# Two-layer trunk: gated linear recurrence, then gated three-branch attention, with LayerNorm

A Trainium2 kernel in Tile, and a series of changes to it. Each change is traced through the code, then its result is given.

The kernel runs 256 tokens of width 2048 through a gated linear recurrence layer and then a layer of attention with a compressed, a selected and a window branch, each followed by an output projection, a scaled residual and LayerNorm. The fp32 operands of the projections are split by ScalarE and VectorE into a rounded part and a remainder (`hi`, `lo`), and TensorE adds three products per step in PSUM. Weights stream by DMA through the `wr`, `wh` and `wl` slots of `wts`, with extra slots in `wide` while that pool is open; activations live in the four-slot tags `ah`, `al`, `bh` and `bl` of `acts`. PSUM has two pools of four banks, `pj` for projections and `mx` for the rest. Tile derives all waits from the tiles that each instruction reads and writes, and pools opened and closed in turn reuse the same SBUF.

## The inputs

The reference program's inputs, by name, type and shape:

~~~text
x: float32 [1, 256, 2048]
positions: int32 [1, 256]
hgrn_lb_logits: float32 [1, 2048]
l0_w_in: float32 [2048, 8192]
l0_g_norm: float32 [2048]
l0_w_out: float32 [2048, 2048]
l0_ln_g: float32 [2048]
l0_ln_b: float32 [2048]
l1_w_in: float32 [2048, 7216]
l1_cmp_pos_k: float32 [32, 128]
l1_cmp_w1_k: float32 [4096, 256]
l1_cmp_w2_k: float32 [256, 128]
l1_cmp_pos_v: float32 [32, 128]
l1_cmp_w1_v: float32 [4096, 256]
l1_cmp_w2_v: float32 [256, 128]
l1_w_out: float32 [2048, 2048]
l1_ln_g: float32 [2048]
l1_ln_b: float32 [2048]
l2_w_in: float32 [2048, 4608]
l2_sinks: float32 [32]
l2_w_out: float32 [2048, 2048]
l2_ln_g: float32 [2048]
l2_ln_b: float32 [2048]
l3_w_in: float32 [2048, 8192]
l3_g_norm: float32 [2048]
l3_w_out: float32 [2048, 2048]
l3_ln_g: float32 [2048]
l3_ln_b: float32 [2048]
~~~

## The kernel

This version passes the check below.

~~~python
import math
from contextlib import ExitStack, nullcontext
import concourse.bass as bass
import concourse.tile as tile
from concourse import mybir
from concourse._compat import with_exitstack
F32 = mybir.dt.float32
F32R = mybir.dt.float32r
I32 = mybir.dt.int32
AF = mybir.ActivationFunctionType
OP = mybir.AluOpType
AX = mybir.AxisListType
PSUM = bass.MemoryType.PSUM
DRAM = bass.MemoryType.DRAM
D = 2048
S = 256
NT = S // 128
KT = D // 128
KG = KT // 4
DEPTH = 2
ALPHA = (2 * DEPTH) ** 0.25
LN_EPS = 1e-5
RMS_EPS = 1e-6
SCALE = 128.0 ** -0.5
NEG = -1.0e30
NB = S // 16 - 1
ORDER = list(range(7)) + list(range(14, 6, -1))
AHEAD = 300
WARM = 8
PT = 2
HOLD = 7
INV_FREQ = [1.0, 0.44036659598350525, 0.1939227432012558, 0.08539710193872452,
            0.03760603070259094, 0.016560440883040428, 0.007292664609849453,
            0.0032114461064338684, 0.0014142135623842478, 0.0006227724370546639,
            0.00027424818836152554, 0.00012076973507646471, 5.3182957344688475e-05,
            2.34199997066753e-05, 1.0313385246263351e-05, 4.541670477919979e-06]
TP1 = 6.28125
TP2 = 254.0 / 2 ** 17
TP3 = 2 * math.pi - TP1 - TP2
ROUND = 12582912.0
PAIRS = list(range(64)) + list(range(127, 63, -1))
C_Q, C_KC, C_VC, C_KS, C_VS, C_KW, C_VW, C_G, C_Z = (
    0, 2048, 2560, 3072, 3584, 4096, 4608, 5120, 5168)
@with_exitstack
def trunk(ctx, tc, a, out):
    nc = tc.nc
    pe, act, dve, pool = nc.tensor, nc.scalar, nc.vector, nc.gpsimd
    x = a["x"].rearrange("o s d -> (o s) d")
    xt = a["xT"].rearrange("(k p) s -> p k s", p=128)
    y = out.rearrange("o s d -> (o s) d")
    consts = ctx.enter_context(tc.tile_pool(name="consts", bufs=1))
    acts = ctx.enter_context(tc.tile_pool(name="acts", bufs=4))
    wts = ctx.enter_context(tc.tile_pool(name="wts", bufs=5, side="right"))
    pj = ctx.enter_context(tc.tile_pool(name="pj", bufs=4, space=PSUM))
    mx = ctx.enter_context(tc.tile_pool(name="mx", bufs=4, space=PSUM))
    dram = ctx.enter_context(tc.tile_pool(name="dram", bufs=1, space=DRAM))
    res1 = dram.tile([S, D], F32, name="res1")
    def pjb(shape):
        return pj.tile(shape, F32, name="pjb", tag="pjb")
    def mxb(shape):
        return mx.tile(shape, F32, name="mxb", tag="mxb")
    def split(hi, lo, src):
        act.activation(hi, src, AF.Copy)
        dve.tensor_tensor(lo, src, hi.bitcast(F32), op=OP.subtract)
    ident = consts.tile([128, 128], F32, name="ident")
    pool.memset(ident, 1.0)
    pool.affine_select(ident, ident, pattern=[[-1, 128]], compare_op=OP.is_equal, fill=0.0,
                       base=0, channel_multiplier=1)
    class Pair:
        def __init__(self, name):
            self.hi = [acts.tile([128, 4, S], F32R, name=name + "h") for _ in range(KG)]
            self.lo = [acts.tile([128, 4, S], F32R, name=name + "l") for _ in range(KG)]
        def put(self, g, t, src):
            c = slice(128 * t, 128 * (t + 1))
            split(self.hi[g][:, :, c], self.lo[g][:, :, c], src)
        def at(self, k, c):
            return self.hi[k // 4][:, k % 4, c], self.lo[k // 4][:, k % 4, c]
    def load(w, j, c0, n):
        raw = slot([128, 2, n], F32, "wr", 3, 1)
        nc.sync.dma_start(raw, w[256 * j:256 * (j + 1), c0:c0 + n].rearrange("(k p) n -> p k n", p=128))
        return raw
    def weights(w, j, c0, n):
        return parts(load(w, j, c0, n))
    wide = ExitStack()
    extra = [None]
    turn = {}
    def widen():
        extra[0] = wide.enter_context(tc.tile_pool(name="wide", bufs=3, side="right"))
    def narrow():
        wide.close()
        extra[0] = None
    widen()
    def slot(shape, dtype, name, n, more):
        turn[name] = i = (turn.get(name, -1) + 1) % (n + more)
        p, b = (extra[0], more) if extra[0] and i >= n else (wts, n)
        return p.tile(shape, dtype, name=name, tag=name, bufs=b)
    def parts(raw):
        hi = slot(list(raw.shape), F32R, "wh", 5, 3)
        lo = slot(list(raw.shape), F32R, "wl", 5, 3)
        with tc.high_priority(AHEAD):
            split(hi, lo, raw)
        return hi, lo
    def tok_step(ps, xs, k, t, wh, wl):
        xh, xl = xs.at(k, slice(128 * t, 128 * (t + 1)))
        pe.matmul(ps, xh, wh, start=(k == 0), stop=False)
        pe.matmul(ps, xh, wl, start=False, stop=False)
        pe.matmul(ps, xl, wh, start=False, stop=(k == KT - 1))
    def project(xs, w, c0, also=None, n=512):
        ps = [pjb([128, n]) for _ in range(NT)]
        for j in range(KT // 2):
            hi, lo = weights(w, j, c0, n)
            for kk in range(2):
                for t in range(NT):
                    tok_step(ps[t], xs, 2 * j + kk, t, hi[:, kk], lo[:, kk])
            if also:
                also(j)
        return ps
    def project_by_tile(xs, w, c0, after, behind=None, halve=False):
        ws = [weights(w, j, c0, 512) for j in range(KT // 2)]
        for t in range(NT):
            n = 256 if halve and t == NT - 1 else 512
            ps = []
            for c in range(0, 512, n):
                ps.append(pjb([128, n]))
                for k in range(KT):
                    hi, lo = ws[k // 2]
                    with tc.issue_after(behind) if behind and k >= HOLD else nullcontext():
                        tok_step(ps[-1], xs, k, t, hi[:, k % 2, c:c + n], lo[:, k % 2, c:c + n])
            behind = after(t, ps if len(ps) > 1 else ps[0])
        return behind
    def project_t(xs, w, c0, before=None):
        ps = [pjb([128, 2, S]) for _ in range(2)]
        for j in range(KT // 2):
            hi, lo = before(j) if before else weights(w, j, c0, 512)
            for kk in range(2):
                k = 2 * j + kk
                xh, xl = xs.at(k, slice(0, S))
                for b in range(4):
                    o = ps[b // 2][:, b % 2]
                    c = slice(128 * b, 128 * (b + 1))
                    pe.matmul(o, hi[:, kk, c], xh, start=(k == 0 and b % 2 == 0), stop=False,
                              skip_group_check=True)
                    pe.matmul(o, hi[:, kk, c], xl, start=False, stop=False, skip_group_check=True)
                    pe.matmul(o, lo[:, kk, c], xh, start=False, stop=(k == KT - 1),
                              skip_group_check=True)
        return ps
    def transposed(src):
        ps = mxb([128, 4, 128])
        for i in range(4):
            last[0] = pe.transpose(ps[:, i], src[:, i], ident).ins
        return ps
    last = [None]
    layer0 = ExitStack()
    masks0 = layer0.enter_context(tc.tile_pool(name="masks0", bufs=1))
    halves = consts.tile([128, 16], F32, name="halves")
    ones = masks0.tile([128, 128], F32R, name="ones")
    own = masks0.tile([128, 128], I32, name="own")
    first = masks0.tile([128, 64], I32, name="first")
    lvl = masks0.tile([128, 6, NT, 64], I32, name="lvl")
    tri = consts.tile([128, NT, 128], F32, name="tri")
    cmask = consts.tile([128, NT, 16], F32, name="cmask")
    lb = consts.tile([128, KT], F32, name="lb")
    oml = consts.tile([128, KT], F32, name="oml")
    cc = consts.tile([128, NT, 32], F32, name="cc")
    ss = consts.tile([128, NT, 32], F32, name="ss")
    g0c = consts.tile([128, KT], F32, name="g0c")
    b0c = consts.tile([128, KT], F32, name="b0c")
    def rsqrt(o, v):
        pool.tensor_tensor(o, v, halves[:, :v.shape[1]], op=OP.pow)
    def columns(p, src):
        r = p.tile([KT, 128], F32, name="rows")
        nc.gpsimd.dma_start(r, src)
        ps = mxb([128, KT])
        pe.transpose(ps, r, ident[:KT, :KT])
        return ps
    def masks(p):
        pool.memset(halves, -0.5)
        act.activation(ones, ident, AF.Identity, bias=1.0, scale=0.0)
        dve.tensor_copy(own, ident)
        dve.tensor_copy(first, ident.rearrange("p (b r) -> p b r", r=2)[:, :, 0])
        lvf = p.tile([128, 6, NT, 64], F32, name="lvf")
        pool.memset(lvf, 1.0)
        for i in range(6):
            m = 2 << i
            for t in range(NT):
                v = lvf[:, i, t].rearrange("p (b j) -> p b j", j=m)
                pool.affine_select(v, v, pattern=[[-2 * m, 64 // m], [0, m]], compare_op=OP.is_ge, fill=0.0,
                                   base=-m * t, channel_multiplier=1)
                pool.affine_select(v, v, pattern=[[2 * m, 64 // m], [0, m]], compare_op=OP.is_ge, fill=0.0,
                                   base=m - 1 + m * t, channel_multiplier=-1)
        dve.tensor_copy(lvl, lvf)
        lt = p.tile([128, 3, KT], F32, name="lt")
        dve.tensor_copy(lt[:, 0], columns(p, a["hgrn_lb_logits"].rearrange("l (h d) -> (l h) d", d=128)))
        dve.tensor_tensor(lt[:, 1], lt[:, 0], lt[:, 0], op=OP.subtract)
        act.activation(lt[:, 1], lt[:, 1], AF.Exp)
        dve.reciprocal(lt[:, 2], lt[:, 1])
        dve.tensor_tensor(lt[:, 2], lt[:, 1], lt[:, 2], op=OP.mult)
        dve.tensor_tensor(lb, lt[:, 2], lt[:, 2], op=OP.subtract)
        dve.tensor_scalar(oml, lb, -1.0, 1.0, op0=OP.mult, op1=OP.add)
    def tables(p):
        dve.tensor_copy(g0c, columns(p, a["l0_ln_g"].rearrange("(k d) -> k d", d=128)))
        dve.tensor_copy(b0c, columns(p, a["l0_ln_b"].rearrange("(k d) -> k d", d=128)))
        ti = p.tile([128, NT], I32, name="ti")
        pool.iota(ti, pattern=[[0, NT]], base=0, channel_multiplier=1)
        dve.tensor_scalar(ti[:, 1:2], ti[:, 1:2], 126, None, op0=OP.bitwise_xor)
        tp = p.tile([128, NT], F32, name="tp")
        dve.tensor_copy(tp, ti)
        dve.tensor_scalar(tp[:, 1:2], tp[:, 1:2], 128.0, None, op0=OP.add)
        tr = p.tile([128, NT, 128], I32, name="tr")
        pool.iota(tr[:, 0], pattern=[[1, 128]], base=0, channel_multiplier=0)
        pool.iota(tr[:, 1].rearrange("p (b j) -> p b j", j=2), pattern=[[-2, 64], [1, 2]], base=254,
                  channel_multiplier=0)
        trf = p.tile([128, NT, 128], F32, name="trf")
        dve.tensor_copy(trf, tr)
        last = p.tile([128, 16], F32, name="last")
        for i, n in enumerate(ORDER + [10 ** 6]):
            pool.memset(last[:, i:i + 1], 16.0 * n + 31.0)
        for t in range(NT):
            dve.tensor_scalar(tri[:, t], trf[:, t], tp[:, t:t + 1], NEG, op0=OP.is_gt, op1=OP.mult)
            dve.tensor_scalar(cmask[:, t], last, tp[:, t:t + 1], NEG, op0=OP.is_gt, op1=OP.mult)
        pi = p.tile([128, NT], I32, name="pi")
        nc.gpsimd.dma_start(pi, a["positions"].rearrange("o (t p) -> p (o t)", p=128))
        pf = p.tile([128, NT], F32, name="pf")
        dve.tensor_copy(pf, pi)
        fr = p.tile([128, 16], F32, name="fr")
        for i, f in enumerate(INV_FREQ):
            pool.memset(fr[:, i:i + 1], f)
        ang = p.tile([128, NT, 16], F32, name="ang")
        kr = p.tile([128, NT, 16], F32, name="kr")
        sn = p.tile([128, NT, 16], F32, name="sn")
        for t in range(NT):
            dve.tensor_scalar(ang[:, t], fr, pf[:, t:t + 1], None, op0=OP.mult)
        dve.tensor_scalar(kr, ang, 1.0 / (2 * math.pi), ROUND, op0=OP.mult, op1=OP.add)
        dve.tensor_scalar(kr, kr, ROUND, None, op0=OP.subtract)
        for c in (TP1, TP2, TP3):
            dve.scalar_tensor_tensor(ang, kr, -c, ang, op0=OP.mult, op1=OP.add)
        dve.tensor_scalar(ang, ang, 3.1415925, -3.1415925, op0=OP.min, op1=OP.max)
        act.activation(ss[:, :, 16:32], ang, AF.Sin)
        act.activation(sn, ang, AF.Sin, scale=0.5)
        dve.tensor_scalar(ss[:, :, 0:16], ss[:, :, 16:32], -1.0, None, op0=OP.mult)
        dve.tensor_tensor(sn, sn, sn, op=OP.mult)
        for c in (0, 16):
            dve.tensor_scalar(cc[:, :, c:c + 16], sn, -2.0, 1.0, op0=OP.mult, op1=OP.add)
    w0 = a["l0_w_in"]
    xT = Pair("a")
    with tc.tile_pool(name="start", bufs=4) as start:
        idle = start.tile([128, 128], F32, name="idle", bufs=1)
        dve.memset(idle, 0.0)
        ps = mxb([128, 128])
        for _ in range(WARM):
            pe.matmul(ps, idle, idle, start=True, stop=True)
        loaded = {}
        def fetch(j):
            xr = start.tile([128, 2, S], F32, name="xr")
            raw = slot([128, 2, 512], F32, "wr", 3, 1)
            for c in (slice(0, 1), slice(1, 2)) if j < 2 else (slice(0, 2),):
                nc.sync.dma_start(xr[:, c], xt[:, 2 * j:2 * j + 2][:, c])
                nc.sync.dma_start(raw[:, c], w0[256 * j:256 * (j + 1), D:D + 512].rearrange(
                    "(k p) n -> p k n", p=128)[:, c])
            loaded[j] = xr, raw
        def before(j):
            if j == 0:
                fetch(0)
                fetch(1)
            if j + 2 < KT // 2:
                fetch(j + 2)
            xr, raw = loaded.pop(j)
            hi, lo = slot([128, 2, 512], F32R, "wh", 5, 3), slot([128, 2, 512], F32R, "wl", 5, 3)
            xh, xl = (v[j // 2][:, 2 * (j % 2):2 * (j % 2) + 2] for v in (xT.hi, xT.lo))
            for c in (slice(0, 1), slice(1, 2)) if j < 2 else (slice(0, 2),):
                split(xh[:, c], xl[:, c], xr[:, c])
                split(hi[:, c], lo[:, c], raw[:, c])
            return hi, lo
        forget = project_t(xT, w0, D, before=before)
    with tc.tile_pool(name="setup", bufs=1) as setup:
        masks(setup)
    oT = Pair("b")
    def recurrence(g, m0, ad, pf, pq):
        f = m0.tile([128, 4, S], F32, name="f")
        kf = m0.tile([128, 4, S], F32, name="kf")
        q0 = m0.tile([128, 4, S], F32, name="q0")
        qf = m0.tile([128, 4, S], F32, name="qf")
        for i in range(2):
            act.activation(f[:, 2 * i:2 * i + 2], pf[i], AF.Sigmoid)
            act.activation(kf[:, 2 * i:2 * i + 2], pf[i], AF.Sigmoid, scale=-1.0)
        for i in range(2):
            act.activation(q0[:, 2 * i:2 * i + 2], pq[i], AF.Copy)
        for h in range(4):
            n = 4 * g + h
            dve.tensor_scalar(f[:, h], f[:, h], oml[:, n:n + 1], lb[:, n:n + 1], op0=OP.mult, op1=OP.add)
            dve.tensor_scalar(kf[:, h], kf[:, h], oml[:, n:n + 1], None, op0=OP.mult)
        dve.tensor_tensor(qf, q0, f, op=OP.mult)
        to = ad.rearrange("p t h s -> p h t s")
        for i in range(3):
            if i < 2:
                qv, kv = (v[:, 2 * i:2 * i + 2].rearrange("p h s -> p (h s)") for v in (q0, kf))
            else:
                qv, kv = (v.rearrange("p h (b r) -> p (h b) r", r=2)[:, :, r] for v, r in ((qf, 1), (kf, 0)))
            pr = m0.tile([128, 512], F32, name="pr", bufs=2)
            hi, lo = (m0.tile([128, 512], F32R, name=n, bufs=2) for n in ("prh", "prl"))
            dve.tensor_tensor(pr, qv, kv, op=OP.mult)
            split(hi, lo, pr)
            ps = mxb([128, 512])
            pe.matmul(ps, ones, hi, start=True, stop=False)
            pe.matmul(ps, ones, lo, start=False, stop=True)
            if i < 2:
                for h in range(2):
                    dve.copy_predicated(to[:, 2 * i + h], own[:, None, :].to_broadcast([128, NT, 128]),
                                        ps.rearrange("p (h t s) -> p h t s", t=NT, s=128)[:, h])
            else:
                dve.copy_predicated(
                    ad.rearrange("p t h (b r) -> p h t b r", r=2)[:, :, :, :, 1],
                    first[:, None, None, :].to_broadcast([128, 4, NT, 64]),
                    ps.rearrange("p (h t b) -> p h t b", t=NT, b=64))
        fm = f.rearrange("p h s -> p (h s)")
        for i in range(7):
            m = 1 << i
            n = 4 * S // (2 * m)
            fv = fm.rearrange("p (b r) -> p b r", r=2)
            if i < 1:
                qv = qf.rearrange("p h (b r j) -> p (h b) r j", r=2, j=m)
                kv = kf.rearrange("p h (b r j) -> p (h b) r j", r=2, j=m)
                dve.tensor_tensor(qv[:, :, 1], qv[:, :, 1], fv[:, :, 0, None].to_broadcast([128, n, m]),
                                  op=OP.mult)
                dve.tensor_tensor(kv[:, :, 0], kv[:, :, 0], fv[:, :, 1, None].to_broadcast([128, n, m]),
                                  op=OP.mult)
            else:
                nb = 64 // m
                qv = qf.rearrange("p h (t b r j) -> p h t b r j", t=NT, r=2, j=m)
                kv = kf.rearrange("p h (t b r j) -> p h t b r j", t=NT, r=2, j=m)
                ft = fm.rearrange("p (h t b r) -> p h t b r", h=4, t=NT, r=2)
                km = m0.tile([128, 4, nb, 2, m], F32, name="km", bufs=2)
                for t in range(NT):
                    act.activation(km[:, :, :, t], kv[:, :, t, :, t], AF.Copy)
                ps = mxb([128, 4, NT, nb, m])
                for h in range(4):
                    qh = qf[:, h]
                    later = bass.AP(tensor=qh.tensor, offset=qh.offset + m,
                                    ap=[qh.ap[0], [128 - m, NT], [2 * m, nb], [1, m]])
                    pe.matmul(ps[:, h], km[:, h].rearrange("p b r j -> p (b r j)"), later, start=True,
                              stop=True)
                for t in range(NT):
                    dve.copy_predicated(
                        ad[:, t].rearrange("p h (b r j) -> p h b r j", r=2, j=m)[:, :, :, 1 - t],
                        lvl[:, i - 1, t].rearrange("p (b j) -> p b j", j=m)[:, None].to_broadcast(
                            [128, 4, nb, m]), ps[:, :, t])
                    earlier = ft[:, :, t, :, t, None].to_broadcast([128, 4, nb, m])
                    later = ft[:, :, t, :, 1 - t, None].to_broadcast([128, 4, nb, m])
                    if i < 6 or t == 1:
                        dve.tensor_tensor(qv[:, :, t, :, 1 - t], qv[:, :, t, :, 1 - t], earlier, op=OP.mult)
                    if i < 6 or t == 0:
                        dve.tensor_tensor(kv[:, :, t, :, t], kv[:, :, t, :, t], later, op=OP.mult)
            if i < 6:
                fn = m0.tile([128, n], F32, name=f"f{i}")
                dve.tensor_tensor(fn, fv[:, :, 0], fv[:, :, 1], op=OP.mult)
                fm = fn
        ps = mxb([128, 4, 128])
        for h in range(4):
            pe.matmul(ps[:, h], kf[:, h, 0:128], qf[:, h, 128:256], start=True, stop=True)
        ao = m0.tile([128, 4, 128], F32, name="ao")
        act.activation(ao, ps, AF.Copy)
        return ao
    def gated(g, m0, ad, ao, v, gz):
        for t in range(NT):
            po = mxb([128, 4, 128])
            for h in range(4):
                c = slice(128 * h, 128 * (h + 1))
                if t:
                    pe.matmul(po[:, h], ao[:, h], v[:, 0, c], start=True, stop=False)
                pe.matmul(po[:, h], ad[:, t, h], v[:, t, c], start=not t, stop=True)
            sq = m0.tile([128, 4, 128], F32, name="sq")
            st = m0.tile([128, 3, 4], F32, name="st", bufs=2)
            act.activation(sq, po, AF.Square)
            dve.tensor_reduce(st[:, 0], sq, axis=AX.X, op=OP.add)
            dve.tensor_scalar(st[:, 1], st[:, 0], 1.0 / 128, RMS_EPS, op0=OP.mult, op1=OP.add)
            rsqrt(st[:, 2], st[:, 1])
            og = m0.tile([128, 4, 128], F32, name="og")
            for h in range(4):
                dve.scalar_tensor_tensor(og[:, h], po[:, h], st[:, 2, h:h + 1], gz[:, t, h], op0=OP.mult,
                                         op1=OP.mult)
            oT.put(g, t, transposed(og))
    with tc.tile_pool(name="m0", bufs=1) as m0:
        ad = m0.tile([128, NT, 4, 128], F32, name="ad")
        pool.memset(ad, 0.0)
        for g in range(4):
            c0 = 512 * g
            pf = project_t(xT, w0, D + c0) if g else forget
            pq = project_t(xT, w0, c0)
            ao = recurrence(g, m0, ad, pf, pq)
            pv = project(xT, w0, 2 * D + c0)
            v = m0.tile([128, NT, 512], F32, name="v")
            for t in range(NT):
                act.activation(v[:, t], pv[t], AF.Copy)
            gn = m0.tile([128, 512], F32, name="gn")
            nc.gpsimd.dma_start(gn, a["l0_g_norm"][None, c0:c0 + 512].to_broadcast([128, 512]))
            pz = project(xT, w0, 3 * D + c0)
            gz = m0.tile([128, NT, 4, 128], F32, name="gz")
            for t in range(NT):
                z = gz[:, t].rearrange("p h d -> p (h d)")
                act.activation(z, pz[t], AF.Silu)
                pool.tensor_tensor(z, z, gn, op=OP.mult)
            gated(g, m0, ad, ao, v, gz)
    layer0.close()
    with tc.tile_pool(name="more", bufs=1) as more:
        tables(more)
    def moments(p, hb, stats, t):
        mv = p.tile([128, 4], F32, name="mv")
        dve.bn_aggr(mv[:, 0:2], stats[:, t])
        dve.tensor_scalar(mv[:, 2:3], mv[:, 1:2], LN_EPS, None, op0=OP.add)
        rsqrt(mv[:, 3:4], mv[:, 2:3])
        return mv
    hT = Pair("a")
    with tc.tile_pool(name="n0", bufs=2) as n0:
        rows = []
        for name in ("l0_ln_g", "l0_ln_b"):
            r = n0.tile([128, D], F32, name=name, bufs=1)
            nc.gpsimd.dma_start(r, a[name][None, :].to_broadcast([128, D]))
            rows.append(r)
        hb = n0.tile([128, NT, D], F32, name="hb", bufs=1)
        stats = n0.tile([128, NT, 4, 6], F32, name="stats", bufs=1)
        for c in range(4):
            cs = slice(512 * c, 512 * (c + 1))
            xr = n0.tile([128, NT, 512], F32, name="xr")
            nc.gpsimd.dma_start(xr, x[:, cs].rearrange("(t p) d -> p t d", p=128))
            def residual(t, ps, c=c, cs=cs, xr=xr):
                dve.scalar_tensor_tensor(hb[:, t, cs], xr[:, t], ALPHA, ps, op0=OP.mult, op1=OP.add)
                dve.bn_stats(stats[:, t, c], hb[:, t, cs])
            def finish(t, ps):
                residual(t, ps)
                mv = moments(n0, hb, stats, t)
                for g in range(KG):
                    h = hb[:, t, 512 * g:512 * (g + 1)]
                    dve.tensor_scalar(h, h, mv[:, 0:1], mv[:, 3:4], op0=OP.subtract, op1=OP.mult)
                    ps = transposed(h.rearrange("p (k d) -> p k d", d=128))
                    h1 = n0.tile([128, 4, 128], F32, name="h1")
                    for k in range(4):
                        n = 4 * g + k
                        act.activation(h1[:, k], ps[:, k], AF.Identity, scale=g0c[:, n:n + 1],
                                       bias=b0c[:, n:n + 1])
                    hT.put(g, t, h1)
                done = last[0]
                for g in range(KG):
                    cs = slice(512 * g, 512 * (g + 1))
                    h = hb[:, t, cs]
                    pool.tensor_tensor(h, h, rows[0][:, cs], op=OP.mult)
                    pool.tensor_tensor(h, h, rows[1][:, cs], op=OP.add)
                nc.gpsimd.dma_start(res1[128 * t:128 * (t + 1), :], hb[:, t])
                return done
            if c < 3:
                for t, ps in enumerate(project(oT, a["l0_w_out"], 512 * c)):
                    residual(t, ps)
            else:
                normed = project_by_tile(oT, a["l0_w_out"], 512 * c, finish)
    w1 = a["l1_w_in"]
    oT = Pair("b")
    def split2(pair, at, src):
        split(pair[0][at], pair[1][at], src)
    def three(o, a, b, start, stop):
        pe.matmul(o, a[0], b[0], start=start, stop=False)
        pe.matmul(o, a[0], b[1], start=False, stop=False)
        pe.matmul(o, a[1], b[0], start=False, stop=stop)
    def rotary(p, t, ps):
        q = p.tile([128, 4, 128], F32, name="qr")
        act.activation(q, ps.rearrange("p (h d) -> p h d", d=128), AF.Copy)
        r = p.tile([128, 2, 4, 32], F32, name="rot", tag="rot", bufs=1)
        c = cc[:, t, None, :].to_broadcast([128, 4, 32])
        s = ss[:, t, None, :].to_broadcast([128, 4, 32])
        pool.tensor_tensor(r[:, 0], q[:, :, 0:32], c, op=OP.mult)
        pool.tensor_tensor(r[:, 1, :, 0:16], q[:, :, 16:32], s[:, :, 0:16], op=OP.mult)
        pool.tensor_tensor(r[:, 1, :, 16:32], q[:, :, 0:16], s[:, :, 16:32], op=OP.mult)
        pool.tensor_tensor(q[:, :, 0:32], r[:, 0], r[:, 1], op=OP.add)
        return q
    class Compression:
        def __init__(self, p, which):
            self.p, self.which = p, which
        def flatten(self, src):
            pos = self.p.tile([32, 128], F32, name="pos", tag="pos")
            nc.gpsimd.dma_start(pos, a["l1_cmp_pos_" + self.which])
            self.w2 = self.p.tile([128, 2, 128], F32, name="w2", bufs=2)
            nc.gpsimd.dma_start(self.w2, a["l1_cmp_w2_" + self.which].rearrange("(b p) n -> p b n", p=128))
            pp = mxb([128, 32])
            pe.transpose(pp, pos, ident[:32, :32])
            pT = self.p.tile([128, 32], F32, name="pT")
            dve.tensor_copy(pT, pp)
            self.fl = self.p.tile([128, 32, 2, 4 * NB], F32R, name="flat", bufs=2)
            c = src.rearrange("p g (c l) -> p l g c", l=16)
            for i in range(2):
                fl = self.p.tile([128, 16, 4, NB], F32, name="fl")
                for b0, n, c0 in (((0, 7, 0), (14, 1, 7), (7, 7, 9)), ((0, 7, 1), (7, 8, 8)))[i]:
                    w = 2 if c0 > 7 else 16
                    for k in range(0, 16, w):
                        o = fl[:, k:k + w, :, b0:b0 + n]
                        j = 16 - w - k
                        pool.tensor_tensor(o, c[:, j:j + w, :, c0:c0 + n],
                                          pT[:, 16 * i + k:16 * i + k + w, None, None]
                                          .to_broadcast([128, w, 4, n]), op=OP.add)
                ls = slice(16 * i, 16 * i + 16)
                split(self.fl[:, ls, 0], self.fl[:, ls, 1], fl.rearrange("p l g n -> p l (g n)"))
        def step(self, i):
            if i == 0:
                self.ps = mxb([8 * NB, 256])
            raw = slot([128, 4, 256], F32, "wr", 3, 1)
            nc.sync.dma_start(raw, a["l1_cmp_w1_" + self.which][512 * i:512 * (i + 1), :].rearrange(
                "(l p) n -> p l n", p=128))
            wh, wl = parts(raw)
            for k in range(4):
                l = 4 * i + k
                both = self.fl[:, l].rearrange("p i n -> p (i n)")
                pe.matmul(self.ps, both, wh[:, k], start=(l == 0), stop=False)
                pe.matmul(self.ps, both, wl[:, k], start=False, stop=(l == 31))
        def hidden(self):
            h = self.p.tile([8 * NB, 256], F32, name="hid", tag="rot")
            act.activation(h, self.ps, AF.Copy)
            ps = mxb([128, 2, 4 * NB])
            for b in range(2):
                pe.matmul(ps[:, b], h[:, 128 * b:128 * (b + 1)], fold, start=True, stop=True)
            hT = self.p.tile([128, 2, 64], F32, name="hidT", tag="pos")[:, :, 0:4 * NB]
            act.activation(hT, ps, AF.Silu)
            return hT
    def key_projection(c0, i, also=None):
        for t, ps in enumerate(project(hT, w1, c0, also)):
            o = 16 + 256 * t + 128 * i
            split2(keys, (slice(None), slice(None), slice(o, o + 128)), transposed(rotary(cp, t, ps)))
    def value_projection(c0, i, also=None):
        for t, ps in enumerate(project(hT, w1, c0, also)):
            split2(vals, (slice(None), t, i), ps)
    with tc.tile_pool(name="cmp", bufs=1) as cp:
        fold = cp.tile([8 * NB, 4 * NB], F32, name="fold")
        dve.tensor_tensor(fold, ident[:8 * NB, 0:4 * NB], ident[:8 * NB, 4 * NB:8 * NB], op=OP.add)
        xk = cp.tile([128, 4, S], F32, name="xk", tag="xk")
        def key_tile(t, ps):
            act.activation(xk[:, :, 128 * t:128 * (t + 1)], transposed(rotary(cp, t, ps)), AF.Copy)
        project_by_tile(hT, w1, C_KC, key_tile, normed)
        narrow()
        attention = ctx.enter_context(ExitStack())
        kv_pool = attention.enter_context(tc.tile_pool(name="kv", bufs=1, side="right"))
        keys = [kv_pool.tile([128, 4, 528], F32R, name=f"keys{i}") for i in range(2)]
        vals = [kv_pool.tile([128, NT, 2, 512], F32R, name=f"vals{i}") for i in range(2)]
        vcb = [kv_pool.tile([128, 512], F32R, name=f"vcb{i}") for i in range(2)]
        pcs = [kv_pool.tile([128, 2, 2, 64], F32R, name=f"pcs{i}") for i in range(NT)]
        for v in pcs:
            act.activation(v, ident[:, 0:1, None, None].to_broadcast([128, 2, 2, 64]), AF.Copy, scale=0.0)
        gates = kv_pool.tile([128, NT, 48], F32, name="gates")
        ck = Compression(cp, "k")
        ck.flatten(xk)
        xv = cp.tile([128, 4, S], F32, name="xv")
        for i, ps in enumerate(project_t(hT, w1, C_VC)):
            act.activation(xv[:, 2 * i:2 * i + 2], ps, AF.Copy)
        cv = Compression(cp, "v")
        cv.flatten(xv)
        key_projection(C_KS, 0, ck.step)
        h = ck.hidden()
        ps = mxb([128, 4, NB])
        for b in range(2):
            pe.matmul(ps, ck.w2[:, b], h[:, b].rearrange("p (g n) -> p g n", n=NB), start=(b == 0), stop=(b == 1))
        kb = cp.tile([128, 4, 16], F32, name="kb")
        pool.memset(kb, 0.0)
        act.activation(kb[:, :, 0:NB], ps, AF.Copy)
        split2(keys, (slice(None), slice(None), slice(0, 16)), kb)
        value_projection(C_VS, 0, cv.step)
        h = cv.hidden()
        hs = cp.tile([128, 2, 4, 8, 16], F32, name="hs", tag="xk")
        pool.memset(hs, 0.0)
        for b in range(2):
            dve.tensor_copy(hs[:, b, :, :, 0:NB], h[:, b].rearrange("p (g n) -> p g n", n=NB)[:, :, None, :]
                            .to_broadcast([128, 4, 8, NB]))
        ps = mxb([128, 4, 128])
        for n in range(4):
            for b in range(2):
                pe.matmul(ps[:, n], hs[:, b, n].rearrange("p r n -> p (r n)"), cv.w2[:, b],
                          start=(b == 0), stop=(b == 1))
        ps = ps.rearrange("p g d -> p (g d)")
        for i in range(2):
            r, o = (slice(64 * b, 64 * b + 64) for b in (i, 1 - i))
            l = slice(64 * i + 32, 64 * i + 64)
            act.activation(vcb[i][r], ps[r], AF.Copy)
            dve.tensor_tensor(vcb[i][l], ps[l], vcb[i][l].bitcast(F32), op=OP.subtract)
            act.activation(vcb[i][o], ident[o, 0:1].to_broadcast([64, 512]), AF.Copy, scale=0.0)
        key_projection(C_KW, 1)
        n = (512 + 48) // 2
        for t, ps in enumerate(project(hT, w1, C_VW, n=n)):
            split2(vals, (slice(None), t, 1, slice(0, n)), ps)
        for t, ps in enumerate(project(hT, w1, C_VW + n, n=n)):
            split2(vals, (slice(None), t, 1, slice(n, 512)), ps[:, 0:512 - n])
            act.activation(gates[:, t], ps[:, 512 - n:n], AF.Sigmoid)
    at = attention.enter_context(tc.tile_pool(name="at", bufs=2))
    def scores(g, t, q):
        qT = [at.tile([128, 4, 128], F32R, name=f"qT{i}") for i in range(2)]
        split2(qT, slice(None), transposed(q))
        n = t + 1
        ps = []
        for h0 in (0, 2):
            p = at.tile([128, 2, 16 + 256 * n], F32, name=f"p{t}")
            pw = p[:, :, 16:].rearrange("p h (j i s) -> p h j i s", i=2, s=128)
            ps.append((p, pw))
            for h in range(2):
                qh = [v[:, h0 + h] for v in qT]
                b = mxb([128, 16 + 256])
                three(b, qh, [v[:, g, 0:272] for v in keys], True, True)
                dve.tensor_tensor(p[:, h, 0:16], b[:, 0:16], cmask[:, t], op=OP.add)
                if t:
                    act.activation(p[:, h, 16:272], b[:, 16:272], AF.Copy)
                    b = mxb([128, 16 + 256])
                    three(b[:, 16:272], qh, [v[:, g, 272:528] for v in keys], True, True)
                dve.tensor_tensor(pw[:, h, t], b[:, 16:272].rearrange("p (i s) -> p i s", i=2),
                                  tri[:, t, None, :].to_broadcast([128, 2, 128]), op=OP.add)
            st = at.tile([128, 3, 3, 2], F32, name="st")
            top, total, fac = st[:, 0], st[:, 1], st[:, 2]
            dve.tensor_reduce(top[:, 0], p[:, :, 0:16], axis=AX.X, op=OP.max)
            for i in range(2):
                dve.tensor_reduce(top[:, 1 + i], pw[:, :, :, i], axis=AX.XY, op=OP.max)
            dve.tensor_scalar(top, top, -1.0e20, -SCALE, op0=OP.max, op1=OP.mult)
            for h in range(2):
                act.activation(p[:, h, 0:16], p[:, h, 0:16], AF.Exp, bias=top[:, 0, h:h + 1], scale=SCALE,
                               accum_out=total[:, 0, h:h + 1])
                for i in range(2):
                    act.activation(pw[:, h, :, i], pw[:, h, :, i], AF.Exp, bias=top[:, 1 + i, h:h + 1],
                                   scale=SCALE, accum_out=total[:, 1 + i, h:h + 1])
            dve.tensor_scalar(total, total, 1.0e-30, None, op0=OP.max)
            dve.reciprocal(fac, total)
            gs = gates[:, t].rearrange("p (i h) -> p i h", i=3)[:, :, 4 * g + h0:4 * g + h0 + 2]
            dve.tensor_tensor(fac, fac, gs, op=OP.mult)
            c = p[:, :, 0:16]
            dve.tensor_tensor(c, c, fac[:, 0, :, None].to_broadcast([128, 2, 16]), op=OP.mult)
            o = pcs[t][:, h0 // 2]
            act.activation(o.rearrange("p h (j n) -> p h j n", n=32)[:, :, :, 0:16],
                           c[:, :, None, :].to_broadcast([128, 2, 2, 16]), AF.Copy)
            dve.tensor_tensor(o[:, :, 16:32], c, o[:, :, 0:16].bitcast(F32), op=OP.subtract)
            for i in range(2):
                for j in range(n):
                    dve.tensor_tensor(pw[:, :, j, i], pw[:, :, j, i],
                                      fac[:, 1 + i, :, None].to_broadcast([128, 2, 128]), op=OP.mult)
        return ps
    def values(g, t, ps):
        b = mxb([128, 2, 128])
        for i in range(2):
            pe.transpose(b[:, i], pcs[t][:, i].rearrange("p h n -> p (h n)").bitcast(F32), ident)
        pc = at.tile([128, 2, 128], F32R, name="pc")
        act.activation(pc, b, AF.Copy)
        pt = []
        for j in range(t + 1):
            for i in range(2):
                b = mxb([128, 4, 128])
                for h in range(4):
                    pe.transpose(b[:, h], ps[h // 2][1][:, h % 2, j, i], ident)
                o = [at.tile([128, 4, 128], F32R, name=f"pt{k}", bufs=PT) for k in range(2)]
                split2(o, slice(None), b)
                pt.append((j, i, o))
        c = slice(128 * g, 128 * (g + 1))
        po = mxb([128, 4, 128])
        for n, (j, i, o) in enumerate(pt):
            three(po, [v[:, j, i, c] for v in vals], o, n == 0, (j, i) == (t, 1))
            for h in range(4) if n == 0 else ():
                pe.matmul(po[:, h], vcb[h % 2][:, c], pc[:, h // 2], start=False, stop=False,
                          skip_group_check=True)
        o = at.tile([128, 4, 128], F32, name="o", bufs=4)
        act.activation(o, po, AF.Copy)
        return o
    def query(g):
        pq = project(hT, w1, C_Q + 512 * g)
        q = [rotary(at, t, pq[t]) for t in range(NT)]
        ps = [scores(g, t, q[t]) for t in range(NT)]
        return [values(g, t, ps[t]) for t in range(NT)]
    def gate(g, os):
        for i, ps in enumerate(project_t(hT, w1, C_Z + 512 * g)):
            zT = at.tile([128, 2, S], F32, name="zT", bufs=1)
            act.activation(zT, ps, AF.Silu)
            for t in range(NT):
                o = os[t][:, 2 * i:2 * i + 2]
                dve.tensor_tensor(o, o, zT[:, :, 128 * t:128 * (t + 1)], op=OP.mult)
        for t in range(NT):
            oT.put(g, t, os[t])
    gate(0, query(0))
    gate(1, query(1))
    os2, os3 = query(2), query(3)
    gate(2, os2)
    gate(3, os3)
    attention.close()
    n1 = ctx.enter_context(tc.tile_pool(name="n1", bufs=2))
    hb = n1.tile([128, NT, D], F32, name="hb", bufs=1)
    stats = n1.tile([128, NT, 8, 6], F32, name="stats", bufs=1)
    def row(name):
        r = n1.tile([128, D], F32, name=name, bufs=1)
        nc.sync.dma_start(r, a[name][None, :].to_broadcast([128, D]))
        return r
    for c in range(4):
        cs = slice(512 * c, 512 * (c + 1))
        xr = n1.tile([128, NT, 512], F32, name="xr")
        def fetch(j, cs=cs, xr=xr):
            if j == 3:
                nc.sync.dma_start(xr, res1[:, cs].rearrange("(t p) d -> p t d", p=128))
        def residual(t, ps, c=c, xr=xr, parts=range(2)):
            n = ps.shape[1] // len(parts)
            for i, u in enumerate(parts):
                h = hb[:, t, 512 * c + 256 * u:512 * c + 256 * (u + 1)]
                dve.scalar_tensor_tensor(h, xr[:, t, 256 * u:256 * (u + 1)], ALPHA, ps[:, n * i:n * (i + 1)],
                                         op0=OP.mult, op1=OP.add)
                dve.bn_stats(stats[:, t, 2 * c + u], h)
        def finish(t, ps):
            if t:
                for u in range(2):
                    residual(t, ps[u], parts=(u,))
            else:
                residual(t, ps)
            mv = moments(n1, hb, stats, t)
            with tc.manual_schedule(engines={mybir.EngineType.DVE}):
                for g, half in ((0, 0), (0, 1), (1, 0), (1, 1), (2, 0), (2, 1), (3, 0), (3, 1)):
                    gs = slice(512 * g, 512 * (g + 1))
                    h = hb[:, t, gs]
                    if half == 0:
                        dve.scalar_tensor_tensor(h, h, mv[:, 0:1], g1[:, gs], op0=OP.subtract, op1=OP.mult)
                        continue
                    if g < 2:
                        act.activation(h, h, AF.Copy, scale=mv[:, 3:4])
                        pool.tensor_tensor(h, h, b1[:, gs], op=OP.add)
                    else:
                        dve.scalar_tensor_tensor(h, h, mv[:, 3:4], b1[:, gs], op0=OP.mult, op1=OP.add)
                    nc.sync.dma_start(y[128 * t:128 * (t + 1), gs], h)
        if c < 3:
            for t, ps in enumerate(project(oT, a["l1_w_out"], 512 * c, fetch)):
                residual(t, ps)
            if c == 1:
                widen()
                g1, b1 = row("l1_ln_g"), row("l1_ln_b")
        else:
            fetch(3)
            project_by_tile(oT, a["l1_w_out"], 512 * c, finish, halve=True)
    wide.close()
_INS = ["x", "xT", "positions", "hgrn_lb_logits", "l0_w_in", "l0_g_norm", "l0_w_out", "l0_ln_g", "l0_ln_b",
        "l1_w_in", "l1_cmp_pos_k", "l1_cmp_w1_k", "l1_cmp_w2_k", "l1_cmp_pos_v", "l1_cmp_w1_v",
        "l1_cmp_w2_v", "l1_w_out", "l1_ln_g", "l1_ln_b"]
def kernel(**inputs):
    import numpy as np
    import concourse.bacc as bacc
    from concourse.bass_utils import run_bass_kernel_spmd
    def reorder(v, axis):
        shape = v.shape
        v = v.reshape(shape[:axis] + (S // 2, 2) + shape[axis + 1:])
        return np.take(v, PAIRS, axis=axis).reshape(shape)
    nc = bacc.Bacc("TRN2", target_bir_lowering=False, num_devices=1)
    arrays, args = {}, {}
    for name in _INS:
        v = np.asarray(inputs["x" if name == "xT" else name])
        if name in ("x", "xT", "positions"):
            v = reorder(v, 1)
        v = np.ascontiguousarray(v[0].T if name == "xT" else v)
        arrays[f"in_{name}_dram"] = v
        args[name] = nc.dram_tensor(f"in_{name}_dram", v.shape, mybir.dt.from_np(v.dtype),
                                    kind="ExternalInput").ap()
    out = nc.dram_tensor("out_0_dram", (1, S, D), F32, kind="ExternalOutput").ap()
    with tile.TileContext(nc, schedule_with_timeline_sim=True) as tc:
        trunk(tc, args, out)
    r = run_bass_kernel_spmd(nc, [arrays], core_ids=[0])
    return reorder(np.asarray(r.results[0]["out_0_dram"]), 1)
~~~

## The check

Each version is built for the chip and then run in the instruction-level simulator with its race detector on. The run must end, and the outputs must be finite and agree with the reference within bounds. A version can fail by a data race (a PSUM bank conflict among them), a semaphore race, a deadlock, NaN or inf, wrong values, a read of memory that it has not written, or a refusal by the build. The simulator fills memory that was never written with NaN and refuses most reads of bytes that still belong to an earlier tile. Tile gives a tile its slot at its first write; tiles of one tag take their slots in the order in which the code first writes them, while other ready work may be reordered; a deadlock over slots is found when the kernel is built.

## Change 1, to the kernel above

~~~diff
--- before.py
+++ after.py
@@ -685,16 +685,14 @@
         return r
     for c in range(4):
         cs = slice(512 * c, 512 * (c + 1))
-        xr = n1.tile([128, NT, 512], F32, name="xr")
-        def fetch(j, cs=cs, xr=xr):
+        def fetch(j, cs=cs):
             if j == 3:
-                nc.sync.dma_start(xr, res1[:, cs].rearrange("(t p) d -> p t d", p=128))
-        def residual(t, ps, c=c, xr=xr, parts=range(2)):
+                nc.sync.dma_start(hb[:, :, cs], res1[:, cs].rearrange("(t p) d -> p t d", p=128))
+        def residual(t, ps, c=c, parts=range(2)):
             n = ps.shape[1] // len(parts)
             for i, u in enumerate(parts):
                 h = hb[:, t, 512 * c + 256 * u:512 * c + 256 * (u + 1)]
-                dve.scalar_tensor_tensor(h, xr[:, t, 256 * u:256 * (u + 1)], ALPHA, ps[:, n * i:n * (i + 1)],
-                                         op0=OP.mult, op1=OP.add)
+                dve.scalar_tensor_tensor(h, h, ALPHA, ps[:, n * i:n * (i + 1)], op0=OP.mult, op1=OP.add)
                 dve.bn_stats(stats[:, t, 2 * c + u], h)
         def finish(t, ps):
             if t:
~~~

The change drops the xr tile of the second layer's output projection; fetch loads res1 straight into hb[:, :, cs], and residual scales and adds in place there. Two things are to be checked: whether every slice h of hb is filled by fetch before residual reads it, and whether scalar_tensor_tensor gives the right result with h as both input and output.

`project` calls `fetch` as `also` for `j` from 0 to 7, and at `j == 3` it issues `nc.sync.dma_start(hb[:, :, cs], ...)`, 512 columns for both token tiles. For `c == 3`, `fetch(3)` stands before `project_by_tile`. `residual` runs only on what `project` returned, or from `finish`, so every read is traced after its load. It reads 256 columns at `512 * c + 256 * u` for `u` 0 and 1: exactly the loaded bytes, and Tile makes the read wait for the DMA. The four blocks are disjoint, so no later load touches a finished one.

`h` is first input and output; the second input, `ps`, is the one operand in PSUM. The Trainium skill (VectorE: DVE Perf Modes) places the overlap hazard in a single-source op whose ports stream two halves and whose output partially overlaps its input. Here there are two tensor inputs and the overlap is exact: each element is read, scaled by `ALPHA`, summed and written back to its own place. `bn_stats` then reads the finished `h`.

Verdict: it passes the check.

Result: the version passed the check.

## Change 2, to the kernel above

This one passes the check and is taken as given; some later changes start from it.

~~~diff
--- before.py
+++ after.py
@@ -144,6 +144,79 @@
                     pe.matmul(o, lo[:, kk, c], xh, start=False, stop=(k == KT - 1),
                               skip_group_check=True)
         return ps
+    class Sums:
+        def __init__(self, p, pair):
+            self.pair = pair
+            self.hi, self.lo = ([acts.tile([128, KT // 2, 128], F32R, name=n) for _ in range(4)]
+                                for n in ("ah", "al"))
+            for m in range(2):
+                q = {}
+                for i in range(2):
+                    for t in range(2):
+                        g, c = m + 2 * i, slice(128 * t, 128 * (t + 1))
+                        q[t, i] = v = p.tile([128, 4, 128], F32, name=f"quarter{t}{i}", bufs=1)
+                        pool.tensor_tensor(v, pair.hi[g][:, :, c].bitcast(F32), pair.lo[g][:, :, c].bitcast(F32),
+                                           op=OP.add)
+                ks = slice(4 * m, 4 * m + 4)
+                a, b, c, d = (p.tile([128, 4, 128], F32, name=f"sum{n}", bufs=1) for n in range(4))
+                pool.tensor_tensor(a, q[1, 0], q[1, 1], op=OP.subtract)
+                pool.tensor_tensor(b, q[0, 0], a, op=OP.subtract)
+                pool.tensor_tensor(c, q[0, 1], b, op=OP.subtract)
+                pool.tensor_tensor(d, q[1, 0], q[0, 0], op=OP.subtract)
+                for v, h, l in zip((a, b, c, d), self.hi, self.lo):
+                    split(h[:, ks], l[:, ks], v)
+        def at(self, i, k):
+            if i < 3:
+                t, kk = ((0, k), (0, KT // 2 + k), (1, KT // 2 + k))[i]
+                return self.pair.at(kk, slice(128 * t, 128 * (t + 1)))
+            return self.hi[i - 3][:, k], self.lo[i - 3][:, k]
+    LEFT = (0, 1, 5, 3, 6, 4, 2)
+    def fast_step(p, w, j, c0):
+        top, bot = load(w, j, c0, 512), load(w, KT // 4 + j, c0, 512)
+        o = []
+        for n in range(4):
+            o.append([slot([128, 2, 512], F32R, v, 5, 3) for v in ("wh", "wl")])
+        a, b = slice(0, 256), slice(256, 512)
+        first, low, s13, s24 = o
+        u, v = (p.tile([128, 2, 512], F32, name="ws", bufs=4) for _ in range(2))
+        with tc.high_priority(AHEAD):
+            pool.tensor_tensor(u[:, :, a], top[:, :, a], top[:, :, b], op=OP.add)
+            pool.tensor_tensor(u[:, :, b], bot[:, :, b], top[:, :, b], op=OP.add)
+            pool.tensor_tensor(v[:, :, a], u[:, :, a], bot[:, :, b], op=OP.add)
+            pool.tensor_tensor(v[:, :, b], v[:, :, a], bot[:, :, a], op=OP.add)
+            split(first[0][:, :, a], first[1][:, :, a], top[:, :, a])
+            split(low[0], low[1], bot)
+            split(s13[0], s13[1], u)
+            split(s24[0], s24[1], v)
+        return [(x[0][:, :, c], x[1][:, :, c]) for x, c in (
+            (first, a), (low, a), (low, b), (s13, a), (s13, b), (s24, a), (s24, b))]
+    def fast(p, sums, w, c0, bank, also=None):
+        banks = [bank([128, 2, 256]) for _ in range(4)]
+        ps = [banks[i // 2][:, i % 2] for i in range(7)]
+        for j in range(KT // 4):
+            right = fast_step(p, w, j, c0)
+            for i in range(7):
+                for kk in range(2):
+                    k = 2 * j + kk
+                    xh, xl = sums.at(LEFT[i], k)
+                    wh, wl = (v[:, kk] for v in right[i])
+                    end = k == KT // 2 - 1
+                    pe.matmul(ps[i], xh, wh, start=(k == 0 and i % 2 == 0), stop=False, skip_group_check=True)
+                    pe.matmul(ps[i], xh, wl, start=False, stop=False, skip_group_check=True)
+                    pe.matmul(ps[i], xl, wh, start=False, stop=end, skip_group_check=True)
+            if also:
+                also(j)
+        return ps
+    def fast_sum(p, ps, put):
+        e, w, x, u = (p.tile([128, 256], F32, name="quarter" + n) for n in "ewxu")
+        act.activation(e, ps[0], AF.Copy)
+        put(0, 0, ps[1], OP.add, e)
+        dve.tensor_tensor(w, ps[5], e, op=OP.subtract)
+        dve.tensor_tensor(x, ps[4], w, op=OP.add)
+        dve.tensor_tensor(u, ps[3], w, op=OP.add)
+        put(0, 1, ps[2], OP.add, u)
+        put(1, 1, ps[3], OP.add, x)
+        put(1, 0, ps[6], OP.subtract, x)
     def transposed(src):
         ps = mxb([128, 4, 128])
         for i in range(4):
~~~

## Change 3, on top of change 2

~~~diff
--- before.py
+++ after.py
@@ -482,8 +482,9 @@
         dve.tensor_scalar(mv[:, 2:3], mv[:, 1:2], LN_EPS, None, op0=OP.add)
         rsqrt(mv[:, 3:4], mv[:, 2:3])
         return mv
-    hT = Pair("a")
     with tc.tile_pool(name="n0", bufs=2) as n0:
+        sums = Sums(n0, oT)
+        hT = Pair("a")
         rows = []
         for name in ("l0_ln_g", "l0_ln_b"):
             r = n0.tile([128, D], F32, name=name, bufs=1)
@@ -519,9 +520,17 @@
                     pool.tensor_tensor(h, h, rows[1][:, cs], op=OP.add)
                 nc.gpsimd.dma_start(res1[128 * t:128 * (t + 1), :], hb[:, t])
                 return done
-            if c < 3:
+            def put(t, i, ps, sign, v, c=c, xr=xr):
+                h = hb[:, t, 512 * c + 256 * i:512 * c + 256 * (i + 1)]
+                dve.scalar_tensor_tensor(h, xr[:, t, 256 * i:256 * (i + 1)], ALPHA, ps, op0=OP.mult, op1=OP.add)
+                pool.tensor_tensor(h, h, v, op=sign)
+            if c == 0:
                 for t, ps in enumerate(project(oT, a["l0_w_out"], 512 * c)):
                     residual(t, ps)
+            elif c < 3:
+                fast_sum(n0, fast(n0, sums, a["l0_w_out"], 512 * c, (pjb, mxb)[c - 1]), put)
+                for t in range(NT):
+                    dve.bn_stats(stats[:, t, c], hb[:, t, cs])
             else:
                 normed = project_by_tile(oT, a["l0_w_out"], 512 * c, finish)
     w1 = a["l1_w_in"]
@@ -752,6 +761,7 @@
     n1 = ctx.enter_context(tc.tile_pool(name="n1", bufs=2))
     hb = n1.tile([128, NT, D], F32, name="hb", bufs=1)
     stats = n1.tile([128, NT, 8, 6], F32, name="stats", bufs=1)
+    sums = Sums(n1, oT)
     def row(name):
         r = n1.tile([128, D], F32, name=name, bufs=1)
         nc.sync.dma_start(r, a[name][None, :].to_broadcast([128, D]))
@@ -789,11 +799,18 @@
                     else:
                         dve.scalar_tensor_tensor(h, h, mv[:, 3:4], b1[:, gs], op0=OP.mult, op1=OP.add)
                     nc.sync.dma_start(y[128 * t:128 * (t + 1), gs], h)
-        if c < 3:
+        def put(t, i, ps, sign, v, c=c, xr=xr):
+            h = hb[:, t, 512 * c + 256 * i:512 * c + 256 * (i + 1)]
+            dve.scalar_tensor_tensor(h, xr[:, t, 256 * i:256 * (i + 1)], ALPHA, ps, op0=OP.mult, op1=OP.add)
+            pool.tensor_tensor(h, h, v, op=sign)
+            dve.bn_stats(stats[:, t, 2 * c + i], h)
+        if c == 0:
+            widen()
             for t, ps in enumerate(project(oT, a["l1_w_out"], 512 * c, fetch)):
                 residual(t, ps)
+        elif c < 3:
+            fast_sum(n1, fast(n1, sums, a["l1_w_out"], 512 * c, (pjb, mxb)[c - 1], lambda j: fetch(j + 1)), put)
             if c == 1:
-                widen()
                 g1, b1 = row("l1_ln_g"), row("l1_ln_b")
         else:
             fetch(3)
~~~

The change uses Sums, fast and fast_sum for column blocks 1 and 2 of both output projections, creates hT after sums, and calls widen at block 0. Two things are to be checked: whether the slots of tags ah and al pass correctly between sums and hT, and whether n0 and n1 with their added tiles fit in SBUF beside acts, wts and wide.

`acts` has four slots each for `ah` and `al`. `Sums(n0, oT)` fills them with 4 KiB tiles, written in the code after the last reads of `xT`. `fast` reads them at `c` 1 and 2, and `hT.put` first writes its tiles in `finish` at `c == 3`. Those reads need nothing from `hT`, so the slots pass on.

`n0` stands beside `consts` (2.4 KiB), `acts` (4 × 16 = 64), `wts` (12 + 20 + 20 = 52) and `wide` (4 + 12 + 12 = 28): 146.4 KiB. The Trainium skill (SBUF — State Buffer) gives about 208 KiB usable per partition, which leaves 61.6.

`n0` takes 16 for the two LayerNorm rows, 16 for `hb`, 8 for `xr`, 4 for `h1`, and now 8 for `quarter00` to `quarter11`, 8 for `sum0` to `sum3`, 16 for `ws` and 8 for the double-buffered tiles of `fast_sum`. That is 84 KiB before `stats` and `mv`. `n1` has the same fault, 80 beside 28 of `wide` in 89.6, but `n0` comes first and cannot be placed.

Verdict: the build refuses it.

Result: the version was refused by the build.

~~~text
ValueError: Not enough space for pool "n0" with 84.25 kb per partition, max_allocated=0 in MemoryType.SB. There was 61.40625 kb per partition left
  Pool allocated at kernel.py:485
  line 842, in kernel: trunk(tc, args, out)
~~~

## Change 4, to the kernel above

~~~diff
--- before.py
+++ after.py
@@ -693,8 +693,7 @@
             n = ps.shape[1] // len(parts)
             for i, u in enumerate(parts):
                 h = hb[:, t, 512 * c + 256 * u:512 * c + 256 * (u + 1)]
-                dve.scalar_tensor_tensor(h, xr[:, t, 256 * u:256 * (u + 1)], ALPHA, ps[:, n * i:n * (i + 1)],
-                                         op0=OP.mult, op1=OP.add)
+                dve.scalar_tensor_tensor(h, h, ALPHA, ps[:, n * i:n * (i + 1)], op0=OP.mult, op1=OP.add)
                 dve.bn_stats(stats[:, t, 2 * c + u], h)
         def finish(t, ps):
             if t:
~~~

The change makes residual in the second layer's output projection read h, its own output slice of hb, as the scaled operand in place of xr; fetch is unchanged. Two things are to be checked: whether each xr slot is released for the next column block's fetch, and whether h holds its block of res1 when residual reads it.

`xr` has two slots in `n1`. `fetch` writes each tile by DMA, and with the operand changed that DMA is the tile's one accessor. Its slot is free when the load lands, so blocks 2 and 3 reuse the slots of blocks 0 and 1. Release holds, while the block of `res1` stays in `xr`.

`hb` is `n1.tile([128, NT, D], F32, name="hb", bufs=1)`, 16 KiB in space that `attention.close()` gave back. The lines that write it are the `scalar_tensor_tensor` in `residual` and, after the four blocks of a token tile, those in `finish`. The first access is therefore `residual` at `c` 0, `t` 0, `u` 0, where the same instruction reads `hb[:, 0, 0:256]` and makes the tile's first write.

`at` and `n1` both begin directly above `acts`; `at` begins with the `qr` tiles of `rotary(at, t, pq[t])`, `n1` with `hb`. The input `h` thus addresses bytes that still belong to `qr`, and the read is refused. A chip would scale leftover query data by `ALPHA` and normalise it.

Verdict: it reads memory that it has not written, or goes out of bounds.

Result: the version read memory that it had not written, or went out of bounds.

~~~text
RuntimeError: Attempt to read data for sbuf tensor hb_9334 (id: 1302) accessed memory that's potentially conflicting with
  - qr_8541 (line 463, id: 1218)
~~~

## Change 5, on top of change 2

~~~diff
--- before.py
+++ after.py
@@ -29,6 +29,7 @@
 WARM = 8
 PT = 2
 HOLD = 7
+WS = 4
 INV_FREQ = [1.0, 0.44036659598350525, 0.1939227432012558, 0.08539710193872452,
             0.03760603070259094, 0.016560440883040428, 0.007292664609849453,
             0.0032114461064338684, 0.0014142135623842478, 0.0006227724370546639,
@@ -151,14 +152,15 @@
                                 for n in ("ah", "al"))
             for m in range(2):
                 q = {}
+                both = [p.tile([128, 2, 4, 128], F32, name="ws", bufs=WS) for _ in range(4)]
                 for i in range(2):
                     for t in range(2):
                         g, c = m + 2 * i, slice(128 * t, 128 * (t + 1))
-                        q[t, i] = v = p.tile([128, 4, 128], F32, name=f"quarter{t}{i}", bufs=1)
+                        q[t, i] = v = both[t][:, i]
                         pool.tensor_tensor(v, pair.hi[g][:, :, c].bitcast(F32), pair.lo[g][:, :, c].bitcast(F32),
                                            op=OP.add)
                 ks = slice(4 * m, 4 * m + 4)
-                a, b, c, d = (p.tile([128, 4, 128], F32, name=f"sum{n}", bufs=1) for n in range(4))
+                a, b, c, d = (both[2 + n // 2][:, n % 2] for n in range(4))
                 pool.tensor_tensor(a, q[1, 0], q[1, 1], op=OP.subtract)
                 pool.tensor_tensor(b, q[0, 0], a, op=OP.subtract)
                 pool.tensor_tensor(c, q[0, 1], b, op=OP.subtract)
@@ -178,7 +180,7 @@
             o.append([slot([128, 2, 512], F32R, v, 5, 3) for v in ("wh", "wl")])
         a, b = slice(0, 256), slice(256, 512)
         first, low, s13, s24 = o
-        u, v = (p.tile([128, 2, 512], F32, name="ws", bufs=4) for _ in range(2))
+        u, v = (p.tile([128, 2, 512], F32, name="ws", bufs=WS) for _ in range(2))
         with tc.high_priority(AHEAD):
             pool.tensor_tensor(u[:, :, a], top[:, :, a], top[:, :, b], op=OP.add)
             pool.tensor_tensor(u[:, :, b], bot[:, :, b], top[:, :, b], op=OP.add)
@@ -208,7 +210,7 @@
                 also(j)
         return ps
     def fast_sum(p, ps, put):
-        e, w, x, u = (p.tile([128, 256], F32, name="quarter" + n) for n in "ewxu")
+        e, w, x, u = (p.tile([128, 256], F32, name="quarter" + n, bufs=1) for n in "ewxu")
         act.activation(e, ps[0], AF.Copy)
         put(0, 0, ps[1], OP.add, e)
         dve.tensor_tensor(w, ps[5], e, op=OP.subtract)
@@ -482,8 +484,9 @@
         dve.tensor_scalar(mv[:, 2:3], mv[:, 1:2], LN_EPS, None, op0=OP.add)
         rsqrt(mv[:, 3:4], mv[:, 2:3])
         return mv
-    hT = Pair("a")
     with tc.tile_pool(name="n0", bufs=2) as n0:
+        sums = Sums(n0, oT)
+        hT = Pair("a")
         rows = []
         for name in ("l0_ln_g", "l0_ln_b"):
             r = n0.tile([128, D], F32, name=name, bufs=1)
@@ -493,10 +496,9 @@
         stats = n0.tile([128, NT, 4, 6], F32, name="stats", bufs=1)
         for c in range(4):
             cs = slice(512 * c, 512 * (c + 1))
-            xr = n0.tile([128, NT, 512], F32, name="xr")
-            nc.gpsimd.dma_start(xr, x[:, cs].rearrange("(t p) d -> p t d", p=128))
-            def residual(t, ps, c=c, cs=cs, xr=xr):
-                dve.scalar_tensor_tensor(hb[:, t, cs], xr[:, t], ALPHA, ps, op0=OP.mult, op1=OP.add)
+            nc.gpsimd.dma_start(hb[:, :, cs], x[:, cs].rearrange("(t p) d -> p t d", p=128))
+            def residual(t, ps, c=c, cs=cs):
+                dve.scalar_tensor_tensor(hb[:, t, cs], hb[:, t, cs], ALPHA, ps, op0=OP.mult, op1=OP.add)
                 dve.bn_stats(stats[:, t, c], hb[:, t, cs])
             def finish(t, ps):
                 residual(t, ps)
@@ -752,22 +754,21 @@
     n1 = ctx.enter_context(tc.tile_pool(name="n1", bufs=2))
     hb = n1.tile([128, NT, D], F32, name="hb", bufs=1)
     stats = n1.tile([128, NT, 8, 6], F32, name="stats", bufs=1)
+    sums = Sums(n1, oT)
     def row(name):
         r = n1.tile([128, D], F32, name=name, bufs=1)
         nc.sync.dma_start(r, a[name][None, :].to_broadcast([128, D]))
         return r
     for c in range(4):
         cs = slice(512 * c, 512 * (c + 1))
-        xr = n1.tile([128, NT, 512], F32, name="xr")
-        def fetch(j, cs=cs, xr=xr):
+        def fetch(j, cs=cs):
             if j == 3:
-                nc.sync.dma_start(xr, res1[:, cs].rearrange("(t p) d -> p t d", p=128))
-        def residual(t, ps, c=c, xr=xr, parts=range(2)):
+                nc.sync.dma_start(hb[:, :, cs], res1[:, cs].rearrange("(t p) d -> p t d", p=128))
+        def residual(t, ps, c=c, parts=range(2)):
             n = ps.shape[1] // len(parts)
             for i, u in enumerate(parts):
                 h = hb[:, t, 512 * c + 256 * u:512 * c + 256 * (u + 1)]
-                dve.scalar_tensor_tensor(h, xr[:, t, 256 * u:256 * (u + 1)], ALPHA, ps[:, n * i:n * (i + 1)],
-                                         op0=OP.mult, op1=OP.add)
+                dve.scalar_tensor_tensor(h, h, ALPHA, ps[:, n * i:n * (i + 1)], op0=OP.mult, op1=OP.add)
                 dve.bn_stats(stats[:, t, 2 * c + u], h)
         def finish(t, ps):
             if t:
@@ -789,11 +790,18 @@
                     else:
                         dve.scalar_tensor_tensor(h, h, mv[:, 3:4], b1[:, gs], op0=OP.mult, op1=OP.add)
                     nc.sync.dma_start(y[128 * t:128 * (t + 1), gs], h)
-        if c < 3:
+        def put(t, i, ps, sign, v, c=c):
+            h = hb[:, t, 512 * c + 256 * i:512 * c + 256 * (i + 1)]
+            dve.scalar_tensor_tensor(h, h, ALPHA, ps, op0=OP.mult, op1=OP.add)
+            pool.tensor_tensor(h, h, v, op=sign)
+            dve.bn_stats(stats[:, t, 2 * c + i], h)
+        if c == 0:
+            widen()
             for t, ps in enumerate(project(oT, a["l1_w_out"], 512 * c, fetch)):
                 residual(t, ps)
+        elif c < 3:
+            fast_sum(n1, fast(n1, sums, a["l1_w_out"], 512 * c, (pjb, mxb)[c - 1], lambda j: fetch(j + 1)), put)
             if c == 1:
-                widen()
                 g1, b1 = row("l1_ln_g"), row("l1_ln_b")
         else:
             fetch(3)
~~~

The change builds sums in both layers with temporaries under tag ws, loads residual inputs directly into hb, and runs blocks 1 and 2 of the second layer's output projection through fast. Two things are to be checked: whether WS slots suffice for the ws tiles of Sums and fast_step, and whether hb[:, :, cs] holds its input before residual or put reads it.

A `ws` tile is 4 KiB in both uses, and the tag has `WS` = 4 slots. For `m == 0`, `both` takes all four: two hold the quarters, `both[2]` holds `a` and `b`, `both[3]` holds `c` and `d`. Their readers are four subtractions and four `split` calls into `ah` and `al`, which need no tile of `m == 1`, so all four come free for the second round. `fast_step` takes two per step, `u` and `v`, freed by `split(s13[0], s13[1], u)` and `split(s24[0], s24[1], v)`. Those write `wh` and `wl`, where a step uses four of eight slots.

In the first layer the DMA from `x` into `hb[:, :, cs]` is traced before the projection that leads to `residual`. In the second, block 0 loads at `j == 3` of `project`; blocks 1 and 2 call `fetch(j + 1)` with `j` 0 to 3, so the load issues at `j == 2`, before `fast_sum` calls `put`; block 3 calls `fetch(3)` outright. Tile makes each read of `h` wait for its load, and the in-place update overlaps exactly. Space suffices as well: without `xr` and the separate temporaries, `n0` takes 52 KiB before `stats` and `mv` where 61.6 remain, and `n1` takes 52 beside 28 of `wide` in 89.6.

Verdict: it passes the check.

Result: the version passed the check.

## Change 6, on top of change 5

~~~diff
--- before.py
+++ after.py
@@ -496,9 +496,10 @@
         stats = n0.tile([128, NT, 4, 6], F32, name="stats", bufs=1)
         for c in range(4):
             cs = slice(512 * c, 512 * (c + 1))
-            nc.gpsimd.dma_start(hb[:, :, cs], x[:, cs].rearrange("(t p) d -> p t d", p=128))
-            def residual(t, ps, c=c, cs=cs):
-                dve.scalar_tensor_tensor(hb[:, t, cs], hb[:, t, cs], ALPHA, ps, op0=OP.mult, op1=OP.add)
+            xr = n0.tile([128, NT, 512], F32, name="xr")
+            nc.gpsimd.dma_start(xr, x[:, cs].rearrange("(t p) d -> p t d", p=128))
+            def residual(t, ps, c=c, cs=cs, xr=xr):
+                dve.scalar_tensor_tensor(hb[:, t, cs], xr[:, t], ALPHA, ps, op0=OP.mult, op1=OP.add)
                 dve.bn_stats(stats[:, t, c], hb[:, t, cs])
             def finish(t, ps):
                 residual(t, ps)
@@ -521,9 +522,17 @@
                     pool.tensor_tensor(h, h, rows[1][:, cs], op=OP.add)
                 nc.gpsimd.dma_start(res1[128 * t:128 * (t + 1), :], hb[:, t])
                 return done
-            if c < 3:
+            def put(t, i, ps, sign, v, c=c, xr=xr):
+                h = hb[:, t, 512 * c + 256 * i:512 * c + 256 * (i + 1)]
+                dve.scalar_tensor_tensor(h, xr[:, t, 256 * i:256 * (i + 1)], ALPHA, ps, op0=OP.mult, op1=OP.add)
+                pool.tensor_tensor(h, h, v, op=sign)
+            if c == 0:
                 for t, ps in enumerate(project(oT, a["l0_w_out"], 512 * c)):
                     residual(t, ps)
+            elif c < 3:
+                fast_sum(n0, fast(n0, sums, a["l0_w_out"], 512 * c, (pjb, mxb)[c - 1]), put)
+                for t in range(NT):
+                    dve.bn_stats(stats[:, t, c], hb[:, t, cs])
             else:
                 normed = project_by_tile(oT, a["l0_w_out"], 512 * c, finish)
     w1 = a["l1_w_in"]
@@ -761,14 +770,16 @@
         return r
     for c in range(4):
         cs = slice(512 * c, 512 * (c + 1))
-        def fetch(j, cs=cs):
+        xr = n1.tile([128, NT, 512], F32, name="xr")
+        def fetch(j, cs=cs, xr=xr):
             if j == 3:
-                nc.sync.dma_start(hb[:, :, cs], res1[:, cs].rearrange("(t p) d -> p t d", p=128))
-        def residual(t, ps, c=c, parts=range(2)):
+                nc.sync.dma_start(xr, res1[:, cs].rearrange("(t p) d -> p t d", p=128))
+        def residual(t, ps, c=c, xr=xr, parts=range(2)):
             n = ps.shape[1] // len(parts)
             for i, u in enumerate(parts):
                 h = hb[:, t, 512 * c + 256 * u:512 * c + 256 * (u + 1)]
-                dve.scalar_tensor_tensor(h, h, ALPHA, ps[:, n * i:n * (i + 1)], op0=OP.mult, op1=OP.add)
+                dve.scalar_tensor_tensor(h, xr[:, t, 256 * u:256 * (u + 1)], ALPHA, ps[:, n * i:n * (i + 1)],
+                                         op0=OP.mult, op1=OP.add)
                 dve.bn_stats(stats[:, t, 2 * c + u], h)
         def finish(t, ps):
             if t:
@@ -790,9 +801,9 @@
                     else:
                         dve.scalar_tensor_tensor(h, h, mv[:, 3:4], b1[:, gs], op0=OP.mult, op1=OP.add)
                     nc.sync.dma_start(y[128 * t:128 * (t + 1), gs], h)
-        def put(t, i, ps, sign, v, c=c):
+        def put(t, i, ps, sign, v, c=c, xr=xr):
             h = hb[:, t, 512 * c + 256 * i:512 * c + 256 * (i + 1)]
-            dve.scalar_tensor_tensor(h, h, ALPHA, ps, op0=OP.mult, op1=OP.add)
+            dve.scalar_tensor_tensor(h, xr[:, t, 256 * i:256 * (i + 1)], ALPHA, ps, op0=OP.mult, op1=OP.add)
             pool.tensor_tensor(h, h, v, op=sign)
             dve.bn_stats(stats[:, t, 2 * c + i], h)
         if c == 0:
~~~

The change brings back xr tiles for the residual inputs of both layers and runs blocks 1 and 2 of the first layer's output projection through fast and fast_sum. Two things are to be checked: whether n0 with xr, ws and the quarter tiles fits in SBUF beside acts, wts and wide, and whether hT's first writes wait for the last reads of sums.

Beside `n0` stand `consts` (2.4 KiB), `acts` (four tags of four 4 KiB slots, 64), `wts` (`wr` 12, `wh` 20, `wl` 20, together 52) and `wide` (4 + 12 + 12 = 28), since `narrow()` comes only in the second layer. The sum is 146.4 KiB. The Trainium skill (SBUF — State Buffer) gives 224 KiB less 16 of descriptor scratch, about 208, so 61.6 remain.

`n0` holds `ws` at 4 × 4 = 16 KiB, the four `quarter` tiles of `fast_sum` at 1 each = 4, the rows `l0_ln_g` and `l0_ln_b` = 16, `hb` = 16, `h1` at 2 × 2 = 4, and `xr` at 2 × 4 = 8. That is 64 KiB before `stats` and `mv`, over the remaining space by more than 2 KiB.

The second place is sound: `fast` reads `sums` at `c` 1 and 2, `hT.put` first writes the `ah` and `al` slots at `c == 3`, and those reads need nothing from `hT`. The pool `n0` cannot be placed, so the build stops there.

Verdict: the build refuses it.

Result: the version was refused by the build.

~~~text
ValueError: Not enough space for pool "n0" with 64.25 kb per partition, max_allocated=0 in MemoryType.SB. There was 61.40625 kb per partition left
  Pool allocated at kernel.py:487
  line 844, in kernel: trunk(tc, args, out)
~~~
